# A change to a kernel

A Trainium2 kernel in raw Bass. Each change is traced through the code before it is run; then its result is given, and at the end why.

## The inputs

From the reference program:

~~~python
D_MODEL = 1024
BATCH = 1
SEQ = 2048
DEPTH = 1
MEM_LEN = 256
SB_HEADS = 4
SB_HEAD_DIM = 128
SB_WIDTH = SB_HEADS * SB_HEAD_DIM
Q_BLOCK = 128
POOL_WINDOWS = (2, 4, 8, 16)
POOL_GROUPS = 4
POOL_GROUP_DIM = 128
POOL_WIDTH = POOL_GROUPS * POOL_GROUP_DIM
LRU_BLOCKS = 8
LRU_BLOCK_DIM = 64
LRU_WIDTH = LRU_BLOCKS * LRU_BLOCK_DIM
CONV_WIDTH = 4
LRU_C = 8.0
XA_HEADS = 4
XA_HEAD_DIM = 128
XA_WIDTH = XA_HEADS * XA_HEAD_DIM
N_BRANCH = 4
BRANCH_WIDTH = 512
DN_ALPHA = (2 * DEPTH) ** 0.25
DN_BETA = (8 * DEPTH) ** -0.25
LN_EPS = 1e-5
SPLIT_SIZES = (SB_WIDTH, SB_WIDTH, SB_WIDTH, SB_WIDTH, POOL_WIDTH, POOL_WIDTH, LRU_WIDTH, LRU_WIDTH, XA_WIDTH, XA_WIDTH, N_BRANCH * D_MODEL)
IN_WIDTH = 10 * 512 + N_BRANCH * D_MODEL
kernel_name = 'hybrid_stickbreak_pool_rglru_memxattn'
_drawn_inputs = setup_inputs
def setup_inputs(seed: int = 0) -> dict:
    key = jax.random.key(seed)
    ks = jax.random.split(key, 20)
    f32 = jnp.float32
    nrm = lambda k, shape, fan_in, mult=1.0: jax.random.normal(k, shape, f32) * (fan_in ** -0.5) * mult
    x = jax.random.normal(ks[0], (BATCH, SEQ, D_MODEL), f32)
    mem = jax.random.normal(ks[1], (BATCH, MEM_LEN, D_MODEL), f32)
    w_in = nrm(ks[2], (DEPTH, D_MODEL, IN_WIDTH), D_MODEL)
    w_pool = nrm(ks[3], (DEPTH, POOL_GROUPS, POOL_GROUP_DIM, POOL_GROUP_DIM), POOL_GROUP_DIM)
    pool_scale = 1.0 + 0.02 * jax.random.normal(ks[4], (DEPTH, POOL_WIDTH), f32)
    conv_w = nrm(ks[5], (DEPTH, CONV_WIDTH, LRU_WIDTH), CONV_WIDTH)
    conv_b = 0.01 * jax.random.normal(ks[6], (DEPTH, LRU_WIDTH), f32)
    w_rg = nrm(ks[7], (DEPTH, LRU_BLOCKS, LRU_BLOCK_DIM, LRU_BLOCK_DIM), LRU_BLOCK_DIM)
    b_rg = 0.01 * jax.random.normal(ks[8], (DEPTH, LRU_WIDTH), f32)
    w_ig = nrm(ks[9], (DEPTH, LRU_BLOCKS, LRU_BLOCK_DIM, LRU_BLOCK_DIM), LRU_BLOCK_DIM)
    b_ig = 0.01 * jax.random.normal(ks[10], (DEPTH, LRU_WIDTH), f32)
    a_c = jax.random.uniform(ks[11], (DEPTH, LRU_WIDTH), f32, minval=0.9, maxval=0.999)
    sig = a_c ** (1.0 / LRU_C)
    lru_L = jnp.log(sig) - jnp.log1p(-sig)
    w_mem_kv = nrm(ks[12], (DEPTH, D_MODEL, 2 * XA_WIDTH), D_MODEL)
    w_branch = nrm(ks[13], (DEPTH, N_BRANCH, BRANCH_WIDTH, D_MODEL), BRANCH_WIDTH, DN_BETA)
    w_out = nrm(ks[14], (DEPTH, D_MODEL, D_MODEL), D_MODEL, DN_BETA)
    ln_g = 1.0 + 0.02 * jax.random.normal(ks[15], (DEPTH, D_MODEL), f32)
    ln_b = 0.02 * jax.random.normal(ks[16], (DEPTH, D_MODEL), f32)
    return {'x': x, 'mem': mem, 'w_in': w_in, 'w_pool': w_pool, 'pool_scale': pool_scale,
            'conv_w': conv_w, 'conv_b': conv_b, 'w_rg': w_rg, 'b_rg': b_rg, 'w_ig': w_ig, 'b_ig': b_ig,
            'lru_L': lru_L, 'w_mem_kv': w_mem_kv, 'w_branch': w_branch, 'w_out': w_out,
            'ln_g': ln_g, 'ln_b': ln_b}
def setup_inputs(seed=0):
    import zlib
    import numpy as np
    out = dict(_drawn_inputs(seed))
    spreads = {}
    factors = {'mem': 6.048,
     'pool_scale': 200.0,
     'conv_b': 200.0,
     'b_rg': 200.0,
     'b_ig': 200.0,
     'w_mem_kv': 5.701,
     'ln_g': 23.431,
     'ln_b': 23.421,
     'conv_w': 25.984,
     'w_rg': 64.0,
     'w_ig': 37.592,
     'lru_L': 44.536}
    for name, (base, spread) in spreads.items():
        noise = np.random.default_rng([zlib.crc32(name.encode()), seed]).standard_normal(out[name].shape)
        drawn = base * np.exp(spread * noise) if base else spread * noise
        out[name] = __import__('jax').numpy.asarray(drawn.astype(out[name].dtype))
    for name, factor in factors.items():
        out[name] = (out[name] * factor).astype(out[name].dtype)
    return out
~~~

## The kernel

This version passes the check below. Parts that the changes do not touch are left out, as marked.

~~~python
from contextlib import ExitStack
import concourse.bass as bass
from concourse import mybir
F32 = mybir.dt.float32
F32R = mybir.dt.float32r
ALU = mybir.AluOpType
ACT = mybir.ActivationFunctionType
AX_X = mybir.AxisListType.X
P = 128
SEQ = 2048
D = 1024
MEM = 256
HALVES = 2
T = SEQ // HALVES
C = 512
# ... lines 16 to 52 left out
BLOCKS = C // P
# ... lines 54 to 58 left out
def wait_if(engine, semaphore, count):
    if count > 0:
        engine.wait_ge(semaphore, count)
# ... lines 62 to 69 left out
STEPS = [steps_of(h) for h in range(HALVES)]
# ... lines 71 to 102 left out
def build(nc, xt, xrow, memt, w8, w4, wgate, wpool, prm, cst, ln_g, ln_b, out):
    with ExitStack() as ctx:
# ... lines 105 to 108 left out
        def sem(name):
            return ctx.enter_context(nc.semaphore(name))
# ... lines 111 to 117 left out
        R = 148
# ... lines 119 to 142 left out
        REST = at("REST", R + 32, [BLOCKS, C + 2])
        WTH = at("WTH", R + 40.03125, [2, BLOCKS, HALF], F32R)
        KC = [at(f"KC{i}", R + 48.03125 + 4 * i, [2, C], F32R) for i in range(2)]
        KEEP = at("KEEP", R + 56.03125, [2, C + 2])
# ... lines 147 to 151 left out
        PS = [at(f"PS{i}", R + 32 + 4.0625 * i, [HALO + T]) for i in range(2)]
        PLH = at("PLH", R + 40.125, [T], F32R)
        PLL = at("PLL", R + 44.125, [T], F32R)
        PU = at("PU", R + 48.25, [HALO + T])
        PG = [at(f"PG{i}", R + 52.3125 + 4 * i, [T]) for i in range(2)]
        WPR = at("WPR", R, [HEADS, P])
        WPH = at("WPH", R + 2, [HEADS, P], F32R)
        WPL = at("WPL", R + 28, [HEADS, P], F32R)
        LI_ = [at(f"LI{i}", R + k, [T]) for i, k in enumerate((0, 4, 44.03125))]
        LR_ = [at(f"LR{i}", R + k, [T]) for i, k in enumerate((28, 8, 52.0625))]
        LI, LR = [LI_[i] for i in (0, 1, 0, 2)], [LR_[i] for i in (0, 1, 0, 2)]
        XC = [at(f"XC{i}", R + 32 + 4 * i, [T]) for i in range(2)]
        LU_ = [at(f"LU{i}", R + k, [4 + T]) for i, k in enumerate((48.03125, 40))]
        LG = [at(f"LG{i}", R + 52.0625 + 4 * i, [T]) for i in range(2)]
        LA, LT = at("LA", R + 60.0625, [T]), at("LT", R + 64.0625, [T])
        WGR = at("WGR", R + 68.25, [2, P])
        XQH = at("XQH", R + 32, [T], F32R)
        PR = [at(f"PR{c}", R + 36 + 4 * c, [C // P, MEM]) for c in range(NC)]
        PTH = [at(f"PTH{c}", R + k, [MEM // P, C], F32R) for c, k in enumerate((44, 60.25))]
        PTL = [at(f"PTL{c}", R + k, [MEM // P, C], F32R) for c, k in enumerate((0, 64.25))]
        XQL = at("XQL", R + 48, [T], F32R)
        XQR = at("XQR", R + 48, [T])
        AG = [at(f"AG{i}", R + 52 + 4 * i, [T]) for i in range(2)]
        KM = [at(f"KM{i}", R + 68.25 + i, [MEM], F32R) for i in range(2)]
        VM = [at(f"VM{i}", R + k, [MEM // P, P], F32R) for i, k in enumerate((70.25, 28))]
        WO = [[at(f"WO{i}H", 32 * i, [KD, C], F32R), at(f"WO{i}L", 32 * i + 16, [KD, C], F32R)] for i in range(2)]
        MERGED = at("MERGED", 64, [FT, T])
        MH = [at(f"MH{i}", 96 + 4 * i, [KD, P], F32R) for i in range(2)]
        ML = [at(f"ML{i}", 104 + 4 * i, [KD, P], F32R) for i in range(2)]
        LNG = at("LNG", R + 28, [D])
        LNB = at("LNB", R + 16, [D])
        RES = [at(f"RES{i}", R + k, [D]) for i, k in enumerate((20, 64.25, 24))]
        OR = [at(f"OR{i}", k, [KD, P]) for i, k in enumerate((112, 116, 120, 134, 124, 138, 128, 142))]
        XBE = {b: at(f"XBE{b}", R + k, [2, C]) for b, k in ((T3, 0), (T3 + 1, 12), (T1, 4), (T1 + 1, 8))}
        XRAW = [at(f"XRAW{j}", R + 32 + 8 * j, [2, T]) for j in range(KD // 2)]
        CRAW = at("CRAW", 96, [C_ALL])
        MW = at("MW", 32, [MEM_TILES, KD, P])
        MRAW = at("MRAW", R + 8, [KD, MEM])
        KMA = [at(f"KMA{i}", R + 24 + 4 * i, [HEADS, MEM], F32R) for i in range(2)]
        VMA = [at(f"VMA{i}", R + k, [HEADS, MEM // P, P], F32R) for i, k in enumerate((16, 64.25))]
        pk_q = nc.dram_tensor("pk_q", (HALVES, HEADS, P, T), F32).ap()
        pk_k = nc.dram_tensor("pk_k", (HEADS, P, SEQ // C, 2, C), F32).ap()
        pk_v = nc.dram_tensor("pk_v", (HEADS, P, SEQ // P, 2, P), F32).ap()
        pk_y = nc.dram_tensor("pk_y", (2, P, T), F32).ap()
        pk_m = nc.dram_tensor("pk_m", (FT, P, T), F32).ap()
        km_keep = nc.dram_tensor("km_keep", (2, P, HEADS * MEM), F32).ap()
        vm_keep = nc.dram_tensor("vm_keep", (2, P, HEADS * MEM), F32).ap()
        def bank(name):
            return ctx.enter_context(nc.psum_tensor(name, [P, C], F32))
        J = [bank(f"J{i}") for i in range(3)]
        Z0, Z1, JX, ACC, OB = bank("Z0"), bank("Z1"), bank("JX"), bank("ACC"), bank("OB")
        ZB, TB_ = [Z0, Z1], [JX, ACC]
        BR = [[Z0, Z1], [ACC, OB]]
        KBANK = [ACC, OB, JX, J[2]]
        ROWS = J + [JX, Z0, Z1, ACC, OB]
        w_raw, w_hi, s_raw = [sem(f"w_raw{i}") for i in range(2)], sem("w_hi"), sem("s_raw")
        a_lo, s_lo, t_lo = sem("a_lo"), sem("s_lo"), sem("t_lo")
        pr_done, cp_done, ad_done = sem("pr_done"), sem("cp_done"), sem("ad_done")
        x_in, t_raw, x_hi, x_lo = [sem(f"x_in{i}") for i in range(KD // 2)], sem("t_raw"), sem("x_hi"), sem("x_lo")
        big_raw = [sem(f"big_raw{k}") for k in range(FT)]
        c_in, c_made, exp_l, small = sem("c_in"), sem("c_made"), sem("exp_l"), sem("small")
        m_in = [sem(f"m_in{i}") for i in range(2)]
        mk_hi, mk_kept = sem("mk_hi"), sem("mk_kept")
        mk_done, mk_free, mv_done, mv_free = sem("mk_done"), sem("mk_free"), sem("mv_done"), sem("mv_free")
        q_kept, k_kept, y_kept = sem("q_kept"), sem("k_kept"), sem("y_kept")
        v_kept = [sem("v_hi_kept"), sem("v_lo_kept")]
        k_hi, k_lo, q_in, q_hi, q_lo = sem("k_hi"), sem("k_lo"), sem("q_in"), sem("q_hi"), sem("q_lo")
        k_in, v_in = [sem(f"k_in{i}") for i in range(2)], sem("v_in")
        y_back = sem("y_back")
        v_tr, v_hi, v_blk = sem("v_tr"), sem("v_hi"), sem("v_blk")
        z_done, z_masked, rest_done, share_done = sem("z_done"), sem("z_masked"), sem("rest_done"), sem("share_done")
        scan_done, w_done, ones_made = sem("scan_done"), sem("w_done"), sem("ones_made")
        wt_done, wt_hi, wt_lo, pv_done = sem("wt_done"), sem("wt_hi"), sem("wt_lo"), sem("pv_done")
        sig, sil, y_f, y_hi, y_lo = sem("sig"), sem("sil"), sem("y_f"), sem("y_hi"), sem("y_lo")
        b_raw, b_hi, b_lo = [sem(f"b_raw{i}") for i in range(2)], sem("b_hi"), sem("b_lo")
        branch_done, gate_sig, mu_done, merged = sem("branch_done"), sem("gate_sig"), sem("mu_done"), sem("merged")
        m_kept, mb_in, m_back = [sem(f"m_kept{i}") for i in range(2)], [sem(f"mb_in{i}") for i in range(2)], sem("m_back")
        pw_in, pw_hi, pw_lo = sem("pw_in"), sem("pw_hi"), sem("pw_lo")
        pl_f, pl_hi, pl_lo, mix_done = sem("pl_f"), sem("pl_hi"), sem("pl_lo"), sem("mix_done")
        gw_in, xc_act, xc_f = sem("gw_in"), sem("xc_act"), sem("xc_f")
        gates_done, l_sig, l_act = sem("gates_done"), sem("l_sig"), sem("l_act")
        l_var, l_root = sem("l_var"), sem("l_root")
        km_back, vm_back, xq_hi, xq_lo = sem("km_back"), sem("vm_back"), sem("xq_hi"), sem("xq_lo")
        sc_done, pt_hi, mx_done, ex_done = sem("sc_done"), sem("pt_hi"), sem("mx_done"), sem("ex_done")
        nm_done, tr_done, pt_done, xo_done = sem("nm_done"), sem("tr_done"), sem("pt_done"), sem("xo_done")
        wo_hi = sem("wo_hi")
        wo_dve, wo_pool = sem("wo_dve"), sem("wo_pool")
        mt_hi, mt_lod, mt_lop = sem("mt_hi"), sem("mt_lod"), sem("mt_lop")
        row_done, row_free, stat_done = sem("row_done"), sem("row_free"), sem("stat_done")
        xr_in, ln_in, var_done, std_done = [sem(f"xr_in{i}") for i in range(3)], sem("ln_in"), sem("var_done"), sem("std_done")
        inv_done, scaled, o_ready, o_rest = sem("inv_done"), sem("scaled"), sem("o_ready"), sem("o_rest")
        o_out = [sem(f"o_out{i}") for i in range(3)]
        LN = [SM2[:, 32 + 8 * i:40 + 8 * i] for i in range(2)]
        L_MEAN, L_VAR, L_STD, L_INV = 0, 1, 2, 3
        GLAST = HALVES * PAIRS - 1
        S_END = [first_step(half, HEADS) for half in range(HALVES)]
        G_END = [first_group(half, HEADS) for half in range(HALVES)]
        def y_count(half, n, h=KB):
            return half * NB * KB * NC + (n * KB + h) * NC
        def f_count(half, n, f=FT):
            return (half * NB + n) * FT + f
        def add_count(half, n, f=FT):
            return (half * (NB - 1) + n - 1) * FT + f
        def wait_kept(engine, half, n, f):
            engine.wait_ge(m_kept[f % 2], 16 * (half * 14 + n * 4 + f // 2 + 1))
        def quiet(g):
            return LRU0 <= g % PAIRS <= M2
        def raw_block(k, c):
            return XRAW[k // 2][:, :, c * C:(c + 1) * C]
        def sum_of(half, u):
            if half and u in (T2, T2 + 1):
                return raw_block(2 * (u - T2), 1)
            return XBE[u][:] if half and u in XBE else XBS[u][:]
        def unit(half, u):
            return raw_block(*PLAIN[u]) if u in PLAIN else sum_of(half, u), XBH[u][:], XBL[u][:]
        def row_number(t, part):
            return 2 * t + part if t < TB - 2 else 2 * (TB - 2) + 2 * part + t - (TB - 2)
        def places(half, of):
            return of[half], of[half + 1], of[(half + 2) % 3]
        def dest(g):
            kind, n, i = stage_of(g)
            if kind == "head":
                q, k, v = places(g // PAIRS, ST)
                return (v[:, ::-1], q[:]) if i % 2 else (q[:], k[:, ::-1])
            if kind == "merge":
                return GT[2 * i % 4][:], GT[(2 * i + 1) % 4][:]
            if kind == "pool":
                return PU[:, HALO:], PG[i % 2][:]
            if kind == "lru":
                return LU_[i % 2][:, 4:], LG[i % 2][:]
            return XQR[:], AG[i % 2][:]
        block = ctx.enter_context(nc.Block())
        @block.sync
        def _(sp):
            def load_w(g, p):
                if g > GLAST:
                    return
                wait_if(sp, s_raw, 4 * g)
                wait_if(sp, t_lo if p else a_lo, g)
                sp.dma_start(RAW[p][:], w8[MEM_TILES + 2 * (g % PAIRS) + p]).then_inc(w_raw[p], 16)
            def load_b(half, n, i):
# ... lines 293 to 318 left out
            def load_k(half, h, i):
# ... lines 320 to 322 left out
                wait_if(sp, z_done, BLOCKS * (n - 1))
# ... lines 324 to 410 left out
            def merge(half, n):
# ... lines 412 to 420 left out
                if n == 0:
                    sp.wait_ge(z_done, S_END[half])
# ... lines 423 to 549 left out
        def _(pe):
# ... lines 551 to 577 left out
                    wait_if(pe, ad_done, 4 * (g - 1) + 3)
                    wait_if(pe, cp_done, 4 * (g - 1) + 4)
                elif i == 4:
                    wait_if(pe, ad_done, 4 * (g - 1) + 4)
                    if g == 0:
                        pe.wait_ge(mk_free, HEADS)
                elif i == 6:
                    pe.wait_ge(cp_done, 4 * g + 1)
                elif i == 8:
                    pe.wait_ge(s_lo, 2 * g + 2)
                    pe.wait_ge(cp_done, 4 * g + 2)
                elif i == 10:
                    pe.wait_ge(cp_done, 4 * g + 3)
                elif i == 12:
                    pe.wait_ge(t_lo, g + 1)
                    pe.wait_ge(ad_done, 4 * g + 1)
                to, w, w0 = ((a, ONE, 0), (c, SUMMED, 0), (d, ONE, 4), (a, SUMMED, 4), (c, SUMMED, 8), (a, SUMMED, 12),
                             (d, TWO, 0))[i // 2]
                mm = block_product(to, w, w0 + i % 2 * 2, i, i in (0, 2, 4, 12), ks)
                if ks[-1] == 0:
                    return
                if i % 2:
                    mm.then_inc(pr_done, 1)
                if l < 2 * HEADS and l % 2 and i in (10, 12):
                    turn(g, 0 if i == 10 else 1)
            def turn(g, part):
                hh = g // PAIRS * HEADS + g % PAIRS // 2
                v, c = places(g // PAIRS, ST)[2], J[(g + 1) % 2]
                if part:
                    pe.wait_ge(v_blk, 2 * hh + 1)
                else:
                    pe.wait_ge(ad_done, 4 * g + 2)
                for j in range(4):
                    mm = nc.tensor.transpose(c[:, j * P:(j + 1) * P], v[:, (4 * part + j) * P:(4 * part + j + 1) * P],
                                             IDENT[:])
                mm.then_inc(v_tr, 1)
            def pair(g, inside={}):
                for i in range(PIECES):
                    if i in inside:
                        inside[i]()
                    piece(g, i)
            for h in range(HEADS):
                pe.wait_ge(big_raw[h], 16)
                for k in range(KD):
                    if h == 0 and k % (KD // 2) == 0:
                        pe.wait_ge(m_in[2 * k // KD], 16)
                    mm = nc.tensor.matmul(KBANK[h][:, 0:MEM], MW[:, h, k, :], MRAW[:, k, :], start=k == 0,
                                          stop=k == KD - 1)
                mm.then_inc(mk_done, 1)
            def memory_all_values():
                for k in range(HEADS, MEM_TILES):
                    pe.wait_ge(big_raw[k], 16)
                for m in range(MEM // P):
                    to = BR[0][m][:].rearrange("p (h d) -> p h d", h=HEADS)
                    for k in range(KD):
                        mm = nc.tensor.matmul(to, MRAW[:, k, m * P:(m + 1) * P], MW[:, HEADS:, k, :], start=k == 0,
                                              stop=k == KD - 1)
                    mm.then_inc(mv_done, 1)
                pe.wait_ge(c_made, CONSTANTS)
            def scores(half, h, s):
                gs = first_step(half, h) + s
                c, k, j, a, diag, end = STEPS[half][s]
                n = gs // BLOCKS
                if s == 0:
                    pe.wait_ge(q_lo, half * HEADS + h + 1)
                    pe.wait_ge(mk_free, HEADS)
                    pe.wait_ge(mv_free, MEM // P)
                    wait_if(pe, row_free, 2 * TB * half)
# ... lines 646 to 651 stand in the diff
            def turned(half, h, s):
                gs = first_step(half, h) + s
                c, k, j, a, diag, end = STEPS[half][s]
                pe.wait_ge(w_done, gs + 1)
                wait_if(pe, wt_lo, gs - 1)
                n = C - a
                for b in range(n // P):
                    w = REST[:, j, n - P * (b + 1):n - P * b]
                    mm = nc.tensor.transpose(TB_[gs % 2][:, b * P:(b + 1) * P], w, IDENT[:])
                mm.then_inc(wt_done, 1)
            def values(half, h, i):
                n, gp = first_group(half, h) + i // 2, 2 * first_group(half, h) + i
                c, k, j, a, diag, end = STEPS[half][2 * i]
                if diag and j == 0:
                    wait_if(pe, y_f, y_count(half, 0, h) + c)
                pe.wait_ge(wt_lo, 2 * (gp + 1))
                pe.wait_ge(v_in, 16 * (n + 1))
                blocks = j + 2 if diag else BLOCKS
                for b in range(blocks):
                    q = P if diag and b == j + 1 else 0
                    mm = pass3(OB[:, j * P + q:j * P + HALF], (VC[:, BLOCKS - 1 - b, 0, :], VC[:, BLOCKS - 1 - b, 1, :]),
                               (WTH[:, gp % 2, b, q:HALF], WTL[:, gp % 2, b, q:HALF]), diag and j == 0 and b == 0)
                mm.then_inc(pv_done, 1)
            def attention(half, h):
                ns, fill = NS[half], filling(half, h)
                for g, i in fill[:filled(half, h, -1)]:
                    piece(g, i)
                for s in range(ns + TAIL + 1):
                    if s < ns:
                        scores(half, h, s)
                    first = with_values(s) and s < ns + TAIL and s % BLOCKS != 0
                    if first:
                        values(half, h, 2 * ((s - TAIL - 2) // BLOCKS))
                    for k in range(halves_filled(half, h, s - 1), halves_filled(half, h, s)):
                        piece(*fill[k // 2], (k % 2,))
                    if with_values(s) and s < ns + TAIL and not first:
                        values(half, h, 2 * ((s - TAIL - 2) // BLOCKS) + 1)
                    if 0 <= s - TURN < ns:
                        turned(half, h, s - TURN)
            def branch(half, n, i):
                for p in range(2):
                    f = 2 * i + p
                    pe.wait_ge(b_lo, f_count(half, n, f) + 1)
                    wait_if(pe, mu_done, f_count(half, n, f) - 1)
                    for k in range(KB):
                        if f == 0:
                            pe.wait_ge(y_lo, (half * NB + n) * KB + k + 1)
                        for m, (w, y) in enumerate(((BH, YH), (BH, YL), (BL, YH))):
                            for c in range(NC):
                                mm = nc.tensor.matmul(BR[p][c][:], w[p][:, k, :], y[k][:, c * C:(c + 1) * C],
                                                      start=(k == 0 and m == 0), stop=(k == KB - 1 and m == 2))
                    mm.then_inc(branch_done, 1)
            def merge(half, n, inside={}):
                g0 = half * PAIRS + (M0, M1, M2, M3)[n]
                if n:
                    pair(g0, inside)
                for i in range(1, 4):
                    pair(g0 + i)
                    branch(half, n, i - 1)
                branch(half, n, 3)
            def mixing(half, h):
                pe.wait_ge(pl_lo, half * HEADS + h + 1)
                pe.wait_ge(pw_lo, half + 1)
                pe.wait_ge(mu_done, f_count(half, 0))
                wait_if(pe, y_f, y_count(half, 1, h))
                for c in range(NC):
                    s = slice(c * C, (c + 1) * C)
# ... lines 719 to 819 left out
        def _(act):
# ... lines 821 to 936 left out
                hh = g // PAIRS * HEADS + g % PAIRS // 2
                act.wait_ge(v_tr, 2 * hh + part + 1)
                nc.scalar.copy(places(g // PAIRS, STL)[2][:, part * C:(part + 1) * C], J[(g + 1) % 2][:]).then_inc(v_hi, 1)
            def split_keys(g):
                half, h = g // PAIRS, g % PAIRS // 2
                act.wait_ge(ad_done, 4 * g)
                if h >= 2:
                    act.wait_ge(y_kept, 16 * (2 * half + h - 1))
                elif half and h:
                    act.wait_ge(o_ready, TB * half)
                nc.scalar.copy(KHT[h % 2][:], places(half, ST)[1][:]).then_inc(k_hi, 1)
            def pair(g, after={}):
                for i in range(PIECES):
                    piece(g, i)
                    if i in after:
                        after[i]()
            def silu_of(half, n, h, g, raw):
                wait_if(act, branch_done, f_count(half, n - 1) if n else half * NB * FT)
                act.wait_ge(ad_done, 4 * g + 4)
                nc.scalar.activation(Y[h if n else 2 + h % 2][:], raw, ACT.Tanh, scale=0.5).then_inc(sig, 1)
            def unit_hi(half, u):
                raw, hi, lo = unit(half, u)
                if u in PLAIN:
                    act.wait_ge(x_in[PLAIN[u][0] // 2], 16 * (half + 1))
                else:
                    act.wait_ge(t_raw, 8 * half + SUM_ORDER[half].index(u) + 1)
                if half == 0 and u == T4:
                    act.wait_ge(c_made, CONSTANTS)
                if u in PLAIN:
                    if half == 0:
                        if u in (B22, B22 + 1):
                            act.wait_ge(mv_done, MEM // P)
                    elif u in (B21, B21 + 1):
                        act.wait_ge(mt_lop, 6 * half)
                    else:
                        act.wait_ge(row_done, 2 * TB * half - (2 if u in (B11, B11 + 1) else 0))
                elif half:
                    if u in (T3, T3 + 1):
                        act.wait_ge(mt_lop, 6 * half)
                    elif u not in (T4, T4 + 1):
                        act.wait_ge(row_done, 2 * TB * half - (2 if u in (T1, T1 + 1) else 0))
                nc.scalar.copy(hi, raw).then_inc(x_hi, 1)
            def keys_of(h):
                act.wait_ge(mk_done, h + 1)
                nc.scalar.copy(KMA[0][:, h, :], KBANK[h][:, 0:MEM]).then_inc(mk_hi, 1)
            keys_of(0)
            keys_of(1)
            first_tile(0)
            sums_of(0, False)
            unit_hi(0, 0)
            unit_hi(0, 1)
            keys_of(2)
            keys_of(3)
            unit_hi(0, 2)
            unit_hi(0, 3)
            act.wait_ge(c_in, 32)
            for dst, col, n in ((IDENT, C_ID, P), (NEVER, C_NEVER, P)):
                nc.scalar.copy(dst[:], CRAW[:, col:col + n]).then_inc(c_made, 1)
            nc.scalar.copy(COUNT[:].rearrange("p a b -> p (a b)"), CRAW[:, C_CNT:C_ALL]).then_inc(c_made, 1)
            unit_hi(0, 4)
            unit_hi(0, 5)
            def shares(half, h, s):
                gs = first_step(half, h) + s
                c, k, j, a, diag, end = STEPS[half][s]
                act.wait_ge(z_done, gs + 1)
                if diag:
                    act.wait_ge(z_masked, diagonals(half, h, s))
                n = C - a
                wait_if(act, scan_done, gs - 1)
                nc.scalar.activation(KEEP[:, gs % 2, 1:n + 1], ZB[gs % 2][:, 0:n], ACT.Sigmoid, scale=-1.0
                                     ).then_inc(rest_done, 1)
                wait_if(act, w_done, gs - 1)
                nc.scalar.activation(SHARE[gs % 2][:, 0:n], ZB[gs % 2][:, 0:n], ACT.Sigmoid).then_inc(share_done, 1)
            def turned_hi(half, h, s):
                gs = first_step(half, h) + s
                c, k, j, a, diag, end = STEPS[half][s]
                n = j + 1 if diag else BLOCKS
                act.wait_ge(wt_done, gs + 1)
                wait_if(act, pv_done, gs // 2 - 1)
                nc.scalar.copy(WTH[:, gs // 2 % 2, 0:n, j % 2 * P:(j % 2 + 1) * P], TB_[gs % 2][:, 0:n * P].rearrange("p (b q) -> p b q", q=P)
                               ).then_inc(wt_hi, 1)
            def load_queries(half, h):
                act.wait_ge(q_kept, 16 * (half * HEADS + h + 1))
                wait_if(act, z_done, first_step(half, h))
                if h == 0:
                    act.wait_ge(x_lo, NU * (half + 1))
                    act.wait_ge(mk_kept, 64)
                    wait_if(act, o_out[2], 16 * 2 * half)
                act.dma_start(QR[:], pk_q[half, h]).then_inc(q_in, 16)
            def split_queries(half, h):
                act.wait_ge(q_in, 16 * (half * HEADS + h + 1))
                if h == 0:
                    wait_if(act, o_out[0], 16 * 3 * half)
                nc.scalar.mul(QH[:], QR[:], SCALE).then_inc(q_hi, 1)
            def attention(half, h):
                ns, fill = NS[half], filling(half, h)
                split_queries(half, h)
                if h == 0:
                    table(SET_SIGMOID)
                act.wait_ge(k_kept, 32 * (half * HEADS + h + 1))
                silu_of(half, 0, h, half * PAIRS + 2 * h + 1, places(half, ST)[0][:])
                for g, i in fill[:filled(half, h, -1)]:
                    piece(g, i)
                for s in range(ns + TAIL + 1):
                    if 0 <= s - TURN - 1 < ns:
                        turned_hi(half, h, s - TURN - 1)
                    if s < ns:
                        shares(half, h, s)
                    if s == ns and h + 1 < HEADS:
                        load_queries(half, h + 1)
                    if s:
                        for g, i in fill[filled(half, h, s - 2):filled(half, h, s - 1)]:
                            piece(g, i)
            def split_b(half, n, f):
                act.wait_ge(b_raw[f % 2], 16 * (f_count(half, n, f) // 2 + 1))
                wait_if(act, branch_done, f_count(half, n, f) - 1)
                if f < 2 and n == 0:
                    act.wait_ge(z_done, S_END[half])
                elif f < 2:
                    act.wait_ge(sil, (half * NB + n + 1) * KB)
                    if n == 2:
                        act.wait_ge(y_f, y_count(half, n))
                nc.scalar.copy(BH[f % 2][:], BRAW[f % 2][:]).then_inc(b_hi, 1)
            def gate(g, p):
                act.wait_ge(ad_done, 4 * g + 2 + 2 * p)
                d = dest(g)[p]
                nc.scalar.activation(d, d, ACT.Tanh, scale=0.5).then_inc(gate_sig, 1)
            def split_y(half, n, heads=range(KB)):
                act.wait_ge(y_f, y_count(half, n, 3 if len(heads) < KB and heads[0] == 0 else KB))
                if n == 0:
                    act.wait_ge(y_back, 32 * (half + 1))
                if n == 3:
                    act.wait_ge(xo_done, NC * HEADS * (half + 1))
                if n == 2 and heads[0] == 0:
                    act.wait_ge(gates_done, 2 * HEADS * (half + 1))
                for h in heads:
                    nc.scalar.copy(YH[h][:], Y[h][:]).then_inc(y_hi, 1)
            def split_out(half, k):
                act.wait_ge(big_raw[k], 16 * (half + 2))
                act.wait_ge(pr_done, PRODUCTS * PAIRS * (half + 1))
                nc.scalar.copy(WO[k // 4][0][:, :, (k % 4) * P:(k % 4 + 1) * P], OR[k][:]).then_inc(wo_hi, 1)
# ... lines 1078 to 1280 left out
        def _(dve):
# ... lines 1282 to 1384 left out
                        after[i]()
            def silu(half, n, h, raw):
                dve.wait_ge(sig, (half * NB + n) * KB + h + 1)
                y = Y[h if n else 2 + h % 2][:]
                V_.scalar_tensor_tensor(y, y, 1.0, raw, ALU.add, ALU.mult).then_inc(sil, 1)
            def keys_rest(h):
                dve.wait_ge(mk_hi, h + 1)
                V_.tensor_tensor(KMA[1][:, h, :], KBANK[h][:, 0:MEM], KMA[0][:, h, :].bitcast(F32),
                                 ALU.subtract).then_inc(mk_free, 1)
            def first_sums(second):
                a11, a12, a21, a22 = RAW[0][:, 0:4], RAW[0][:, 4:8], RAW[1][:, 0:4], RAW[1][:, 4:8]
                if not second:
                    dve.wait_ge(w_raw[1], 16)
                    V_.tensor_tensor(SR[:, 0:4], a21, a22, ALU.add).then_inc(s_raw, 1)
                    dve.wait_ge(s_raw, 1)
                    V_.tensor_tensor(SR[:, 4:8], SR[:, 0:4], a11, ALU.subtract).then_inc(s_raw, 1)
                    dve.wait_ge(s_raw, 2)
                    V_.tensor_tensor(SR[:, 8:12], a12, SR[:, 4:8], ALU.subtract).then_inc(s_raw, 1)
                else:
                    V_.tensor_tensor(SR[:, 12:16], a11, a21, ALU.subtract).then_inc(s_raw, 1)
            keys_rest(0)
            keys_rest(1)
            rest_of_first(0)
            first_sums(False)
            rest_of_sums(0, False)
            unit_lo(0, 0)
            x_sum(0, T1)
            unit_lo(0, 1)
            x_sum(0, T1 + 1)
            unit_lo(0, 2)
            unit_lo(0, 3)
            keys_rest(2)
            keys_rest(3)
            first_sums(True)
            unit_lo(0, 4)
            unit_lo(0, 5)
            for u in SUM_ORDER[0][2:7]:
                x_sum(0, u)
            L = PRM[:, :, P_NSP]
            dve.wait_ge(c_in, 32)
            link(V_.tensor_scalar(SM[:, KB:2 * KB], L, -1.0, None, ALU.mult))
            link(V_.tensor_tensor(SM[:, 0:KB], SM[:, KB:2 * KB], L, ALU.max))
            def decay_rates():
                dve.wait_ge(exp_l, 1)
                e, t, r, u, acc = (SM2[:, KB * i:KB * (i + 1)] for i in range(5))
                link(V_.tensor_copy(e, SM[:, KB:2 * KB]))
                link(V_.tensor_scalar(t, e, 2.0, None, ALU.add))
                link(V_.reciprocal(r, t))
                link(V_.tensor_tensor(t, e, r, ALU.mult))
                link(V_.tensor_tensor(u, t, t, ALU.mult))
                link(V_.memset(acc, 1.0 / 19.0))
                for k in range(17, 0, -2):
                    link(V_.tensor_tensor(acc, acc, u, ALU.mult))
                    link(V_.tensor_scalar(acc, acc, 1.0 / k, None, ALU.add))
                link(V_.tensor_tensor(acc, acc, t, ALU.mult))
                link(V_.tensor_scalar(acc, acc, -2.0 * LRU_C, None, ALU.mult))
                link(V_.tensor_scalar(e, L, 0.0, LRU_C, ALU.min, ALU.mult))
                link(V_.tensor_tensor(PRM[:, :, P_NSP], acc, e, ALU.add))
                link(V_.tensor_scalar(PRM[:, :, P_NSPH], PRM[:, :, P_NSP], 0.5, None, ALU.mult))
                link(V_.tensor_scalar(PRM[:, :, P_BR:P_BI + 1], PRM[:, :, P_BR:P_BI + 1], 0.5, None, ALU.mult))
                link(V_.memset(HSTATE[:], 0.0))
            def masked(half, h, s):
                gs = first_step(half, h) + s
                a = STEPS[half][s][3]
                dve.wait_ge(z_done, gs + 1)
                z = ZB[gs % 2][:, 0:P]
                V_.tensor_tensor(z, z, NEVER[:], ALU.add).then_inc(z_masked, 1)
            def remainder(half, h, s):
                gs = first_step(half, h) + s
                c, k, j, a, diag, end = STEPS[half][s]
                dve.wait_ge(rest_done, gs + 1)
                n, before = C - a, C - STEPS[half][s - BLOCKS][3]
# ... lines 1457 to 1465 stand in the diff
                n, p, q = j + 1 if diag else BLOCKS, gs // 2 % 2, slice(j % 2 * P, (j % 2 + 1) * P)
                dve.wait_ge(wt_hi, gs + 1)
                wait_if(dve, pv_done, gs // 2 - 1)
                V_.tensor_tensor(WTL[:, p, 0:n, q], TB_[gs % 2][:, 0:n * P].rearrange("p (b q) -> p b q", q=P),
                                 WTH[:, p, 0:n, q].bitcast(F32), ALU.subtract).then_inc(wt_lo, 1)
            def output(half, h, c):
                dve.wait_ge(pv_done, 2 * (first_group(half, h) + (ENDS[half][c] + 1) // BLOCKS))
                dve.wait_ge(sil, half * NB * KB + h + 1)
                y = Y[2 + h % 2][:, c * C:(c + 1) * C]
                V_.tensor_tensor(y, OB[:], y, ALU.mult).then_inc(y_f, 1)
            def rest_queries(half, h):
                dve.wait_ge(q_hi, half * HEADS + h + 1)
                V_.scalar_tensor_tensor(QL[:], QR[:], SCALE, QH[:].bitcast(F32), ALU.mult, ALU.subtract
                                        ).then_inc(q_lo, 1)
            def attention(half, h):
                ns, fill = NS[half], filling(half, h)
                rest_queries(half, h)
                if h == 0:
                    V_.memset(KEEP[:, :, 0:1], 1.0).then_inc(ones_made, 1)
                if h:
                    output(half, h - 1, 1)
                silu(half, 0, h, places(half, ST)[0][:])
                for g, i in fill[:filled(half, h, -1)]:
                    piece(g, i)
                for s in range(ns + TAIL + 1):
                    if 1 <= s <= ns:
                        remainder(half, h, s - 1)
                    if s < ns and STEPS[half][s][4]:
                        masked(half, h, s)
                    if 0 <= s - TURN - 1 < ns:
                        turned_lo(half, h, s - TURN - 1)
                    if s == ENDS[half][0] + TAIL + 1:
                        output(half, h, 0)
                    if s:
                        for g, i in fill[filled(half, h, s - 2):filled(half, h, s - 1)]:
                            piece(g, i)
            def gated(half, n, f):
                dve.wait_ge(branch_done, f_count(half, n, f) + 1)
                dve.wait_ge(gate_sig, f_count(half, n, f) + 1)
                if n == 0 and f >= 2:
                    wait_kept(dve, half, n, f - 2)
                for c in range(NC):
                    s = slice(c * C, (c + 1) * C)
                    to = GT[f % 4][:, s] if n else MB[f % 2][:, s]
                    mm = V_.scalar_tensor_tensor(to, GT[f % 4][:, s], 1.0, BR[f % 2][c][:], ALU.add, ALU.mult)
                mm.then_inc(mu_done, 1)
            def add(half, n, f):
                if n == 0:
                    return
                dve.wait_ge(mu_done, f_count(half, n, f) + 1)
                dve.wait_ge(mb_in[f % 2], 16 * (half * 12 + (n - 1) * 4 + f // 2 + 1))
                wait_if(dve, merged, add_count(half, n, f))
                to = MERGED[:, f, :] if n == NB - 1 and f >= KEPT else MB[f % 2][:]
                V_.tensor_tensor(to, MB[f % 2][:], GT[f % 4][:], ALU.add).then_inc(merged, 1)
            def rest_y(half, n, heads=range(KB)):
                for h in heads:
                    dve.wait_ge(y_hi, (half * NB + n) * KB + h + 1)
                    V_.tensor_tensor(YL[h][:], Y[h][:], YH[h][:].bitcast(F32), ALU.subtract).then_inc(y_lo, 1)
            def merge(half, n, after={}):
                g0 = half * PAIRS + (M0, M1, M2, M3)[n]
                if n:
                    pair(g0, after)
                hooks = {5: lambda: rest_y(half, n)}
                if n == 2:
                    hooks = {1: lambda: recur(half, HEADS - 1),
                             5: lambda: (recurred(half, HEADS - 1), rest_y(half, n, (1,))),
                             9: lambda: (rest_y(half, n, (2, 3)), rest_of_first(g0 + 2))}
# ... lines 1533 to 1576 left out
            def differences(half, h):
                cur, dst = PS[h % 2], PS[POOL_OUT[h]]
                if half == 0:
                    link(V_.tensor_tensor(SM2[:, 0:HALO], cur[:, HALO:2 * HALO], COUNT[:, h, :], ALU.mult))
                    link(V_.tensor_tensor(dst[:, HALO:2 * HALO], SM2[:, 0:HALO], PU[:, HALO:2 * HALO], ALU.subtract))
                a = 2 * HALO if half == 0 else HALO
                V_.scalar_tensor_tensor(dst[:, a:], cur[:, a:], 1.0 / WINDOWS[h], PU[:, a:], ALU.mult,
                                        ALU.subtract).then_inc(pl_f, 1)
            def mixed(half, h):
                dve.wait_ge(mix_done, half * HEADS + h + 1)
                dve.wait_ge(sil, (half * NB + 1) * KB + h + 1)
                for c in range(NC):
                    y = Y[h][:, c * C:(c + 1) * C]
                    V_.scalar_tensor_tensor(y, [Z0, Z1][c][:], PRM[:, h, P_SCALE:P_SCALE + 1], y, ALU.mult, ALU.mult
                                            ).then_inc(y_f, 1)
            def convolve(half, h):
                xc, LU = XC[h % 2], LU_[h % 2]
                dve.wait_ge(xc_act, 3 * (half * HEADS + h) + 3)
                for j in range(1, TAPS):
                    mm = V_.scalar_tensor_tensor(xc[:], LU[:, 1 + j:1 + j + T], PRM[:, h, j:j + 1], xc[:], ALU.mult,
# ... lines 1597 to 1600 left out
            def variance(half, h):
# ... lines 1602 to 1604 left out
                V_.scalar_tensor_tensor(r, r, 1.0, LT[:], ALU.add, ALU.mult).then_inc(l_var, 1)
            def input_gate(half, h):
# ... lines 1607 to 1609 left out
                link(V_.scalar_tensor_tensor(LI[h][:], LI[h][:], 1.0, XC[h % 2][:], ALU.add, ALU.mult))
            def recur(half, h):
# ... lines 1612 to 1614 left out
                link(V_.scalar_tensor_tensor(r, r, 0.5 * ROOT_DOWN, LI[h][:], ALU.mult, ALU.mult))
                link(V_.tensor_copy(SM2[:, 0:1], HSTATE[:, h:h + 1]))
                link(V_.tensor_tensor_scan(LT[:], LA[:], r, SM2[:, 0:1], ALU.mult, ALU.add))
                link(V_.tensor_copy(HSTATE[:, h:h + 1], LT[:, T - 1:T]))
            def recurred(half, h):
                dve.wait_ge(sil, (half * NB + 2) * KB + h + 1)
                for c in range(NC):
                    s = slice(c * C, (c + 1) * C)
                    V_.tensor_tensor(Y[h][:, s], LT[:, s], Y[h][:, s], ALU.mult).then_inc(y_f, 1)
# ... lines 1624 to 1632 left out
            def memory_norm(half, h):
                hh = half * HEADS + h
                for c in range(NC):
# ... lines 1636 to 1638 left out
                    for t in range(C // P):
                        V_.tensor_scalar(PR[c][:, t, :], PR[c][:, t, :], SM[:, m + 12 + t:m + 13 + t], None,
                                         ALU.mult).then_inc(nm_done, 1)
            def memory_queries(half, h):
                dve.wait_ge(xq_hi, half * HEADS + h + 1)
                V_.scalar_tensor_tensor(XQL[:], XQR[:], SCALE, XQH[:].bitcast(F32), ALU.mult, ALU.subtract
# ... lines 1645 to 1655 left out
            def memory_output(half, h):
                hh = half * HEADS + h
                for c in range(NC):
# ... lines 1659 to 1661 left out
                    V_.tensor_tensor(y, BR[1][c][:], y, ALU.mult).then_inc(y_f, 1)
# ... lines 1663 to 1668 left out
            def residual(half, t, part):
# ... lines 1670 to 1672 left out
                V_.scalar_tensor_tensor(RES[t % 3][:, s], RES[t % 3][:, s], ROWS_UP * ALPHA, ROWS[(2 * t + part) % 8][:],
                                        ALU.mult, ALU.add).then_inc(row_free, 1)
                dve.wait_ge(row_free, n)
                V_.bn_stats(STATS[:, t, 6 * part:6 * part + 6], RES[t % 3][:, s]).then_inc(stat_done, 1)
            def centred(half, t):
# ... lines 1678 to 1683 left out
                link(V_.scalar_tensor_tensor(RES[t % 3][:], RES[t % 3][:], ln[:, L_MEAN:L_MEAN + 1], LNG[:],
                                             ALU.subtract, ALU.mult))
            def normed(half, t):
# ... lines 1687 to 1691 left out
                V_.scalar_tensor_tensor(RES[t % 3][:, 0:n], RES[t % 3][:, 0:n], ln[:, L_INV:L_INV + 1], LNB[:, 0:n],
                                        ALU.mult, ALU.add).then_inc(o_ready, 1)
# ... lines 1694 to 1780 left out
        def _(pool):
# ... lines 1782 to 1833 left out
            def weights(half, h, s):
                gs = first_step(half, h) + s
                c, k, j, a, diag, end = STEPS[half][s]
                n = C - a
                pool.wait_ge(share_done, gs + 1)
                pool.wait_ge(scan_done, gs + 1)
                w = REST[:, j, 0:n]
                G_.tensor_tensor(w, w, SHARE[gs % 2][:, 0:n], ALU.mult).then_inc(w_done, 1)
# ... lines 1842 to 1981 left out
~~~

## The check

Each version is built for the chip and then run in the instruction-level simulator with its race detector on. The run must end, and the outputs must be finite and agree with the reference within bounds. A version can fail by a data race, a semaphore race, a deadlock, NaN or inf, wrong values, a read of memory that it has not written, or a refusal by the build. The simulator fills memory that was never written with NaN and refuses most reads of bytes that still belong to an earlier tile.

## Change 1, to the kernel above

~~~diff
--- before.py
+++ after.py
@@ -646,6 +646,7 @@
                 if j == 0:
                     pe.wait_ge(k_in[n % 2], 16 * (n // 2 + 1))
                 wait_if(pe, share_done, gs - 1)
+                wait_if(pe, scan_done, gs - 1)
                 q = slice(c * C + j * P, c * C + (j + 1) * P)
                 pass3(ZB[gs % 2][:, 0:C - a], (QH[:, q], QL[:, q]), (KC[n % 2][:, 0, a:C], KC[n % 2][:, 1, a:C]), True
                       ).then_inc(z_done, 1)
@@ -1457,9 +1458,9 @@
                 if h == 0 and s < 2:
                     dve.wait_ge(ones_made, half + 1)
                 wait_if(dve, wt_done, gs - BLOCKS + 1)
-                g = KEEP[:, gs % 2, 0:n + 1]
-                V_.tensor_tensor_scan(REST[:, j, 0:n + 1], g, g, 1.0 if diag else REST[:, j, before:before + 1], ALU.mult,
-                                      ALU.min).then_inc(scan_done, 1)
+                V_.tensor_tensor_scan(REST[:, j, 0:n + 1], KEEP[:, gs % 2, 0:n + 1], ZB[gs % 2][:, 0:1].broadcast_to([P, n + 1]),
+                                      1.0 if diag else REST[:, j, before:before + 1], ALU.mult, ALU.bypass
+                                      ).then_inc(scan_done, 1)
             def turned_lo(half, h, s):
                 gs = first_step(half, h) + s
                 c, k, j, a, diag, end = STEPS[half][s]
~~~

### Trace

1. The hunks.
 - Hunk 1 (PE, `scores`) adds `wait_if(pe, scan_done, gs - 1)` before `pass3` writes `ZB[gs % 2]`, which is bank Z0 or Z1.
 - Hunk 2 (DVE, `remainder`) drops `g`. The scan's second tensor becomes `ZB[gs % 2][:, 0:1]` broadcast to n+1, and op1 changes from `min` to `bypass`. The start value and output `REST[:, j, 0:n + 1]` stay, as does `scan_done`.

2. Values. The old recurrence was min(keep·state, keep). Keep is a sigmoid or the 1.0 column, so it lies in 0..1. The state starts at 1.0 or at an earlier product, so it is at most 1. The min therefore always picks keep·state. With `bypass` the product passes through if bypass returns its first argument, the ordinary reading; the Trainium skill does not say. Under that reading column 0 of ZB does not enter the result, so the masked value there cannot disturb it.

3. Operand legality. KEEP is fp32 SBUF, ZB is fp32 PSUM and `REST` is SBUF. There is one tensor input from PSUM, within the limit of one on the PSUM page. A step of 0 over up to 513 counts stays on one 4-byte word of the bank. Only one tensor input is in SBUF, so no quadrant pair arises. The ZB column exists: `rest_done` ≥ gs+1 follows ACT's `z_done` ≥ gs+1.

4. Can PE overwrite the bank under the scan? At gs=2, `scores` writes Z0 and waits for `scan_done` ≥ 1, the scan of step 0. At gs=3 it waits for 2, the scan of step 1 on Z1. At gs=10 it waits for 9, which covers step 8 on Z0. The added line closes each reuse. After the last step, `branch` reaches Z0/Z1 only behind `y_lo`. That chain goes back through `y_f`, `pv_done`, `wt_lo`, `wt_done` and `w_done` to `scan_done`, so all scans are finished.

5. Can the new wait form a cycle? Scores gs needs scan gs-2, and that scan waits for `wt_done` ≥ gs-5, the turn of step gs-6. PE issues that turn at loop position gs-6+TURN, before scores gs if TURN ≤ 5. The value of TURN is left out. At gs=10 the need is scan 8 and turn 4. Scan 8 also needs `rest_done` 9 from ACT, which needs `z_done` 9 and `scan_done` 7; all come from earlier steps. DVE's pieces at that point trail PE's by a step. No cycle shows in printed lines.

6. Is DVE's own mask write ordered with the scan's read? `masked` increments `z_masked`; on a diagonal ACT waits on it before the sigmoid that raises `rest_done`, and DVE waits for that. The path goes through completion semaphores, so this pair is ordered.

7. Who else uses bank `ZB[gs % 2]` while the scan runs? ACT's `shares` issues two activations from it. The first writes KEEP and raises `rest_done`. The second reads `ZB[gs % 2][:, 0:n]` into SHARE after `wait_if(act, w_done, gs - 1)`, and raises `share_done`. DVE's printed wait is `rest_done` ≥ gs+1, raised by the first only. At gs=0 both waits of ACT are vacuous: the second sigmoid starts right behind the first, while DVE's scan starts on `rest_done` = 1. Both stream from Z0 over all 128 partitions.

8. Does any line separate them? `remainder` waits on `ones_made` and `wt_done` ≥ gs-3; for gs=10 that is 7, about step 6. Neither mentions share gs. On ACT's side `w_done` ≥ 9 covers weights of step 8, not scan 10. The pool waits on both `share_done` and `scan_done` only afterwards. Hunk 1 orders PE against DVE and leaves ACT aside. The middle step is like the first, and so is the last.

9. Does a pair of reads count? The Trainium skill's PSUM page says that ScalarE and VectorE in one bank and quadrant at once raise `PSUM_COLLISION`, reads against reads included and regardless of address. Reading column 0 alone does not help. Before the change the scan touched only SBUF. The printed ACT/DVE handoffs on TB_ and KBANK are separated by `wt_hi` and `mk_hi`, while this pair has no such handoff.

10. Weighing. Values, PE reuse and operands hold; the cycle question has no printed failure. The unordered ACT share read and DVE scan read of one Z bank come at the first attention step and at later ones. The forecast is a PSUM bank conflict. The main doubt is whether the detector reports two reads.

Verdict before the run: it fails with a data race (chance of passing: 29 in 100).

### Result

The version failed with a data race.

~~~text
PsumBankConflict: PSUM bank conflict (core 0): DVE READ(Z0) and the earlier Activation READ(Z0) both use PSUM bank 3, partitions 0-31, and nothing orders them: the earlier instruction is Activation instruction #54 and engine DVE is only synchronized with Activation instructions through #53.
Prior Instruction I-14612 : ACT Activation out=[dt.float32@SHARE0_129_set:[[512, 128], [1, 128]]] in=[dt.float32@Z0_set:[[512, 128], [1, 128]], 0, 1, 0] func=ActivationFunctionType.Sigmoid  update:S[share_done]++1
Current Instruction I-18798 : DVE TensorScalarPtr wait:S[ones_made]>=1 out=[dt.float32@REST_131_set:[[2056, 128], [1, 129]]] in=[dt.float32@KEEP_135_set:[[1028, 128], [1, 129]], 1, dt.float32@Z0_set:[[512, 128], [0, 129]]] op0=AluOpType.mult reverse0=False op1=AluOpType.bypass reverse1=False apply_transpose=False is_tensor_scalar_addr=False is_scalar_tensor_tensor=True is_tensor_tensor_scan=True negate_second_output=False  update:S[scan_done]++1
~~~

## Trying a fix

Steps 7 to 9 found it: Activation #54 is the SHARE sigmoid of gs=0, reading Z0. DVE knows ACT only through #53, the KEEP sigmoid that raised rest_done. The scan must wait for share_done at gs + 1; the ZB operand can stay.

~~~diff
--- before.py
+++ after.py
@@ -1455,4 +1455,5 @@
                 c, k, j, a, diag, end = STEPS[half][s]
                 dve.wait_ge(rest_done, gs + 1)
+                dve.wait_ge(share_done, gs + 1)
                 n, before = C - a, C - STEPS[half][s - BLOCKS][3]
                 if h == 0 and s < 2:
~~~

The wait puts the scan of step gs behind both sigmoids on its bank, and hunk 1 holds the next PE write and so the next sigmoids behind the scan. Beyond what the KEEP sigmoid before it needs, share gs needs only w_done of step gs-2, hence scan gs-2, so no cycle shows. The pool's position for weights is left out, which leaves a small deadlock risk; the meaning of bypass as op1 is the other doubt. Chance of passing: 87 in 100.

The patched version passed the check.

The run confirms that the scan behind `share_done` ends the conflict, and that the added waits close no cycle, the forecast's doubt about the pool's left-out position included. It also bears out `bypass` in the simulator; the patched version was not run on a chip. The patch cures the fault and keeps both hunks. It gives up the overlap of the scan with the SHARE sigmoid. The older `rest_done` wait is now implied by the new one.

## Why change 1 failed

Two engines that read one PSUM bank and quadrant must be ordered, whatever columns they touch. The rule is in the message and on the Trainium skill's PSUM page, which measures ScalarE-read with VectorE-read there as `PSUM_COLLISION`, mostly with wrong data, so on a chip overlapping reads can return wrong values. Before the change the scan read only SBUF, `KEEP` and a start value from `REST`, so `rest_done` was enough.

The trace in hindsight. Steps 7 to 9 decided it, and they hold. The message settles step 10's doubt whether two reads are reported. Step 2 took `bypass` to return its first argument; the patched version keeps this scan and passes, so in the simulator the values agree. Step 5 rested on the omitted value of `TURN`; the patched version keeps PE's `scan_done` wait and ends, so that wait closes no cycle there. The trace named no second fault, and none showed.

To carry over. When an instruction gains a PSUM operand, list every other engine's access to that bank and quadrant, reads included, and check that each is ordered with it: its waits cover the last earlier access of each engine, not just the one that produced its older input, and the accesses that come after it wait for it, as PE does through hunk 1.
